# Down-projection weights: low parts formed by a negated ScalarE copy and an accumulating GpSimd DMA

A Trainium2 kernel in raw Bass, reviewed for correctness before it was run.

## The reference

~~~python
import jax, jax.numpy as jnp
from jax import lax
import numpy as np
D_MODEL = 1024
BATCH = 1
SEQ = 512
DEPTH = 1
D_PLE = 256
HEAD_DIM = 64
ROPE_DIM = HEAD_DIM // 4
ROPE_THETA = 500000.0
N_HEADS_A = 8
N_HEADS_B = 8
WIDTH_A = N_HEADS_A * HEAD_DIM
WIDTH_B = N_HEADS_B * HEAD_DIM
N_IDX_HEADS = 8
IDX_DIM = 64
TOPK_MAX = 256
Q_BLOCK = 128
EPS = 1e-6
NEG = -1e30
SPLITS = (WIDTH_A, HEAD_DIM, HEAD_DIM, WIDTH_A,
          N_IDX_HEADS * IDX_DIM, IDX_DIM, N_IDX_HEADS,
          WIDTH_B, WIDTH_B, WIDTH_B, N_HEADS_B, WIDTH_B)
D_IN = sum(SPLITS)
def _offsets():
    offs, acc = [], 0
    for w in SPLITS[:-1]:
        acc += w
        offs.append(acc)
    return offs
def rmsnorm(x, g):
    xf = x.astype(jnp.float32)
    y = xf * lax.rsqrt(jnp.mean(xf * xf, axis=-1, keepdims=True) + EPS) * g.astype(jnp.float32)
    return y.astype(x.dtype)
def partial_rope(x, pos):
    half = ROPE_DIM // 2
    freqs = ROPE_THETA ** (-jnp.arange(half, dtype=jnp.float32) / half)
    ang = pos.astype(jnp.float32)[:, None] * freqs[None, :]
    cos = jnp.cos(ang)[None, :, None, :]
    sin = jnp.sin(ang)[None, :, None, :]
    x1 = x[..., :half].astype(jnp.float32)
    x2 = x[..., half:ROPE_DIM].astype(jnp.float32)
    rot = jnp.concatenate([x1 * cos - x2 * sin, x2 * cos + x1 * sin], axis=-1).astype(x.dtype)
    return jnp.concatenate([rot, x[..., ROPE_DIM:]], axis=-1)
def to_blocks(t):
    B, S = t.shape[:2]
    t = t.reshape((B, S // Q_BLOCK, Q_BLOCK) + t.shape[2:])
    return jnp.moveaxis(t, 1, 0)
def from_blocks(t):
    t = jnp.moveaxis(t, 0, 1)
    return t.reshape((t.shape[0], t.shape[1] * t.shape[2]) + t.shape[3:])
def dsa_branch(qa, ka, va, qi, ki, wi):
    B, S = ka.shape[:2]
    topk = min(TOPK_MAX, S // 4)
    nb = S // Q_BLOCK
    key_pos = jnp.arange(S)
    scale = HEAD_DIM ** -0.5
    def block(args):
        blk, q_blk, qi_blk, wi_blk = args
        q_pos = blk * Q_BLOCK + jnp.arange(Q_BLOCK)
        causal = key_pos[None, :] <= q_pos[:, None]
        dots = jnp.einsum('bqhd,bsd->bqhs', qi_blk, ki)
        score = jnp.einsum('bqhs,bqh->bqs', jax.nn.relu(dots).astype(jnp.float32),
                           wi_blk.astype(jnp.float32))
        score = jnp.where(causal[None], score, -jnp.inf)
        _, sel = lax.top_k(score, topk)
        k_sel = jax.vmap(lambda k, i: k[i])(ka, sel)
        v_sel = jax.vmap(lambda v, i: v[i])(va, sel)
        logits = jnp.einsum('bqhd,bqkd->bhqk', q_blk, k_sel).astype(jnp.float32) * scale
        valid = sel <= q_pos[None, :, None]
        logits = jnp.where(valid[:, None], logits, NEG)
        probs = jax.nn.softmax(logits, axis=-1).astype(v_sel.dtype)
        return jnp.einsum('bhqk,bqkd->bqhd', probs, v_sel)
    out = lax.map(block, (jnp.arange(nb), to_blocks(qa), to_blocks(qi), to_blocks(wi)))
    return from_blocks(out)
def fox_branch(qb, kb, vb, log_f):
    B, S = qb.shape[:2]
    nb = S // Q_BLOCK
    key_pos = jnp.arange(S)
    scale = HEAD_DIM ** -0.5
    c = jnp.cumsum(log_f, axis=1)
    c_k = jnp.transpose(c, (0, 2, 1))
    def block(args):
        blk, q_blk, cq_blk = args
        q_pos = blk * Q_BLOCK + jnp.arange(Q_BLOCK)
        causal = key_pos[None, :] <= q_pos[:, None]
        logits = jnp.einsum('bqhd,bshd->bhqs', q_blk, kb).astype(jnp.float32) * scale
        logits = logits + jnp.transpose(cq_blk, (0, 2, 1))[..., None] - c_k[:, :, None, :]
        logits = jnp.where(causal[None, None], logits, NEG)
        probs = jax.nn.softmax(logits, axis=-1).astype(vb.dtype)
        return jnp.einsum('bhqs,bshd->bqhd', probs, vb)
    out = lax.map(block, (jnp.arange(nb), to_blocks(qb), to_blocks(c)))
    return from_blocks(out)
def first_inputs(seed: int = 0) -> dict:
    key = jax.random.key(seed)
    ks = jax.random.split(key, 14)
    f32 = jnp.float32
    nrm = lambda k, shape, fan_in: jax.random.normal(k, shape, f32) * (fan_in ** -0.5)
    x = jax.random.normal(ks[0], (BATCH, SEQ, D_MODEL), f32)
    p = jax.random.normal(ks[1], (DEPTH, BATCH, SEQ, D_PLE), f32)
    w_in = nrm(ks[2], (DEPTH, D_MODEL, D_IN), D_MODEL)
    b_forget = jax.random.uniform(ks[3], (DEPTH, N_HEADS_B), f32, 1.0, 5.0)
    w_branch_a = nrm(ks[4], (DEPTH, WIDTH_A, D_MODEL), WIDTH_A)
    w_branch_b = nrm(ks[5], (DEPTH, WIDTH_B, D_MODEL), WIDTH_B)
    w_merge = nrm(ks[6], (DEPTH, D_MODEL, 2 * D_MODEL), D_MODEL)
    w_out = nrm(ks[7], (DEPTH, D_MODEL, D_MODEL), D_MODEL)
    g_pre = 1.0 + 0.02 * jax.random.normal(ks[8], (DEPTH, D_MODEL), f32)
    g_post = 1.0 + 0.02 * jax.random.normal(ks[9], (DEPTH, D_MODEL), f32)
    w_ple = nrm(ks[10], (DEPTH, D_PLE, D_MODEL), D_PLE)
    w_ple_gate = nrm(ks[11], (DEPTH, D_MODEL, D_MODEL), D_MODEL)
    g_ple = 1.0 + 0.02 * jax.random.normal(ks[12], (DEPTH, D_MODEL), f32)
    return {"x": x, "p": p, "w_in": w_in, "b_forget": b_forget,
            "w_branch_a": w_branch_a, "w_branch_b": w_branch_b, "w_merge": w_merge,
            "w_out": w_out, "g_pre": g_pre, "g_post": g_post, "w_ple": w_ple,
            "w_ple_gate": w_ple_gate, "g_ple": g_ple}
def first_block(x, p, w_in, b_forget, w_branch_a, w_branch_b, w_merge, w_out,
              g_pre, g_post, w_ple, w_ple_gate, g_ple):
    B, S, _ = x.shape
    pos = jnp.arange(S)
    offs = _offsets()
    idx_scale = (N_IDX_HEADS ** -0.5) * (IDX_DIM ** -0.5)
    for i in range(DEPTH):
        h = rmsnorm(x, g_pre[i])
        proj = h @ w_in[i]
        (qa, ka, va, gate_a, qi, ki, wi, qb, kb, vb, fb, gate_b) = jnp.split(proj, offs, axis=-1)
        qa = partial_rope(qa.reshape(B, S, N_HEADS_A, HEAD_DIM), pos)
        ka = partial_rope(ka.reshape(B, S, 1, HEAD_DIM), pos).reshape(B, S, HEAD_DIM)
        qi = partial_rope(qi.reshape(B, S, N_IDX_HEADS, IDX_DIM), pos)
        ki = partial_rope(ki.reshape(B, S, 1, IDX_DIM), pos).reshape(B, S, IDX_DIM)
        wi = wi * idx_scale
        att_a = dsa_branch(qa, ka, va, qi, ki, wi).reshape(B, S, WIDTH_A)
        y_a = (att_a * jax.nn.silu(gate_a)) @ w_branch_a[i]
        log_f = jax.nn.log_sigmoid(fb.astype(jnp.float32) + b_forget[i].astype(jnp.float32))
        att_b = fox_branch(qb.reshape(B, S, N_HEADS_B, HEAD_DIM),
                           kb.reshape(B, S, N_HEADS_B, HEAD_DIM),
                           vb.reshape(B, S, N_HEADS_B, HEAD_DIM), log_f).reshape(B, S, WIDTH_B)
        y_b = (att_b * jax.nn.silu(gate_b)) @ w_branch_b[i]
        m_a, m_b = jnp.split(jax.nn.sigmoid(h @ w_merge[i]), 2, axis=-1)
        out = (m_a * y_a + m_b * y_b) @ w_out[i]
        x = x + rmsnorm(out, g_post[i])
        e = p[i] @ w_ple[i]
        gate = jax.nn.sigmoid(x @ w_ple_gate[i])
        x = x + rmsnorm(gate * e, g_ple[i])
    return x
ROPE_THETA_2 = 10000.0
BLOCK = 128
SWA_HEADS = 8
SWA_KV_HEADS = 2
SWA_GROUP = SWA_HEADS // SWA_KV_HEADS
WINDOW = 128
MLA_HEADS = 8
MLA_NOPE_DIM = 64
MLA_ROPE_DIM = 32
MLA_V_DIM = 64
MLA_QK_DIM = MLA_NOPE_DIM + MLA_ROPE_DIM
Q_LORA_RANK = 384
KV_LORA_RANK = 256
D_FF = -(-8 * D_MODEL // (3 * 256)) * 256
IN_SIZES = [
    SWA_HEADS * HEAD_DIM,
    SWA_KV_HEADS * HEAD_DIM,
    SWA_KV_HEADS * HEAD_DIM,
    Q_LORA_RANK,
    KV_LORA_RANK,
    MLA_ROPE_DIM,
    D_MODEL,
    D_MODEL,
]
IN_WIDTH = int(sum(IN_SIZES))
IN_OFFSETS = [int(v) for v in np.cumsum(IN_SIZES)[:-1]]
def rmsnorm_2(x, g):
    xf = x.astype(jnp.float32)
    xf = xf * lax.rsqrt(jnp.mean(xf * xf, axis=-1, keepdims=True) + EPS)
    return (xf * g.astype(jnp.float32)).astype(x.dtype)
def rope_tables(seq, dim):
    inv = ROPE_THETA_2 ** (-jnp.arange(0, dim, 2, dtype=jnp.float32) / dim)
    ang = jnp.arange(seq, dtype=jnp.float32)[:, None] * inv[None, :]
    return jnp.cos(ang)[:, None, :], jnp.sin(ang)[:, None, :]
def apply_rope(x, cos, sin):
    xf = x.astype(jnp.float32)
    x1, x2 = jnp.split(xf, 2, axis=-1)
    out = jnp.concatenate([x1 * cos - x2 * sin, x2 * cos + x1 * sin], axis=-1)
    return out.astype(x.dtype)
def swa_sink_attention(q, k, v, sinks):
    B, S = q.shape[0], q.shape[1]
    nb = S // BLOCK
    qb = q.reshape(B, nb, BLOCK, SWA_KV_HEADS, SWA_GROUP, HEAD_DIM)
    def band(t):
        tp = jnp.pad(t, ((0, 0), (BLOCK, 0), (0, 0), (0, 0)))
        tb = tp.reshape(B, nb + 1, BLOCK, SWA_KV_HEADS, HEAD_DIM)
        return jnp.concatenate([tb[:, :-1], tb[:, 1:]], axis=2)
    kw, vw = band(k), band(v)
    s = jnp.einsum('bnqhgd,bnkhd->bnhgqk', qb, kw,
                   preferred_element_type=jnp.float32) * (HEAD_DIM ** -0.5)
    qi = jnp.arange(BLOCK)[:, None]
    kj = jnp.arange(2 * BLOCK)[None, :]
    diff = qi - kj + BLOCK
    band_ok = (diff >= 0) & (diff < WINDOW)
    kpos = jnp.arange(nb)[:, None] * BLOCK + kj - BLOCK
    mask = band_ok[None] & (kpos >= 0)[:, None, :]
    s = jnp.where(mask[None, :, None, None], s, -jnp.inf)
    sink = sinks.astype(jnp.float32).reshape(1, 1, SWA_KV_HEADS, SWA_GROUP, 1, 1)
    m = jnp.maximum(jnp.max(s, axis=-1, keepdims=True), sink)
    p = jnp.exp(s - m)
    denom = jnp.sum(p, axis=-1, keepdims=True) + jnp.exp(sink - m)
    p = (p / denom).astype(v.dtype)
    o = jnp.einsum('bnhgqk,bnkhd->bnqhgd', p, vw)
    return o.reshape(B, S, SWA_HEADS * HEAD_DIM)
def mla_attention(q_nope, q_rope, k_nope, k_rope, v):
    B, S = q_nope.shape[0], q_nope.shape[1]
    nb = S // BLOCK
    scale = MLA_QK_DIM ** -0.5
    kpos = jnp.arange(S)
    def to_blocks(t):
        return jnp.moveaxis(t.reshape(B, nb, BLOCK, *t.shape[2:]), 1, 0)
    def one_block(args):
        qn, qr, n = args
        s = (jnp.einsum('bqhd,bkhd->bhqk', qn, k_nope, preferred_element_type=jnp.float32)
             + jnp.einsum('bqhr,bkr->bhqk', qr, k_rope, preferred_element_type=jnp.float32)) * scale
        qpos = n * BLOCK + jnp.arange(BLOCK)
        causal = kpos[None, :] <= qpos[:, None]
        s = jnp.where(causal[None, None], s, -jnp.inf)
        p = jax.nn.softmax(s, axis=-1).astype(v.dtype)
        return jnp.einsum('bhqk,bkhd->bqhd', p, v)
    o = lax.map(one_block, (to_blocks(q_nope), to_blocks(q_rope), jnp.arange(nb)))
    return jnp.moveaxis(o, 0, 1).reshape(B, S, MLA_HEADS * MLA_V_DIM)
def second_inputs(seed: int = 0) -> dict:
    key = jax.random.key(seed)
    ks = jax.random.split(key, 17)
    f32 = jnp.float32
    def w(k, shape, fan_in):
        return jax.random.normal(k, shape, f32) * (fan_in ** -0.5)
    def gain(k, shape):
        return 1.0 + 0.02 * jax.random.normal(k, shape, f32)
    L = DEPTH
    return {
        "x": jax.random.normal(ks[0], (BATCH, SEQ, D_MODEL), f32),
        "mix_norm_g": gain(ks[1], (L, D_MODEL)),
        "w_in": w(ks[2], (L, D_MODEL, IN_WIDTH), D_MODEL),
        "swa_sinks": 0.5 * jax.random.normal(ks[3], (L, SWA_HEADS), f32),
        "q_norm_g": gain(ks[4], (L, Q_LORA_RANK)),
        "w_uq": w(ks[5], (L, Q_LORA_RANK, MLA_HEADS * MLA_QK_DIM), Q_LORA_RANK),
        "kv_norm_g": gain(ks[6], (L, KV_LORA_RANK)),
        "w_ukv": w(ks[7], (L, KV_LORA_RANK, MLA_HEADS * (MLA_NOPE_DIM + MLA_V_DIM)), KV_LORA_RANK),
        "w_o_swa": w(ks[8], (L, SWA_HEADS * HEAD_DIM, D_MODEL), SWA_HEADS * HEAD_DIM),
        "w_o_mla": w(ks[9], (L, MLA_HEADS * MLA_V_DIM, D_MODEL), MLA_HEADS * MLA_V_DIM),
        "w_out": w(ks[10], (L, D_MODEL, D_MODEL), D_MODEL),
        "ffn_norm_g": gain(ks[11], (L, D_MODEL)),
        "w_gate": w(ks[12], (L, D_MODEL, D_FF), D_MODEL),
        "w_up": w(ks[13], (L, D_MODEL, D_FF), D_MODEL),
        "w_down": w(ks[14], (L, D_FF, D_MODEL), D_FF),
        "final_norm_g": gain(ks[15], (D_MODEL,)),
    }
def second_block(x, mix_norm_g, w_in, swa_sinks, q_norm_g, w_uq, kv_norm_g, w_ukv,
              w_o_swa, w_o_mla, w_out, ffn_norm_g, w_gate, w_up, w_down, final_norm_g):
    B, S = x.shape[0], x.shape[1]
    cos_a, sin_a = rope_tables(S, HEAD_DIM)
    cos_b, sin_b = rope_tables(S, MLA_ROPE_DIM)
    for l in range(DEPTH):
        h = rmsnorm_2(x, mix_norm_g[l])
        proj = h @ w_in[l]
        qa, ka, va, q_lat, kv_lat, k_r, g_a, g_b = jnp.split(proj, IN_OFFSETS, axis=-1)
        qa = apply_rope(qa.reshape(B, S, SWA_HEADS, HEAD_DIM), cos_a, sin_a)
        ka = apply_rope(ka.reshape(B, S, SWA_KV_HEADS, HEAD_DIM), cos_a, sin_a)
        va = va.reshape(B, S, SWA_KV_HEADS, HEAD_DIM)
        o_a = swa_sink_attention(qa, ka, va, swa_sinks[l])
        cq = rmsnorm_2(q_lat, q_norm_g[l])
        qb = (cq @ w_uq[l]).reshape(B, S, MLA_HEADS, MLA_QK_DIM)
        q_nope, q_rope = jnp.split(qb, [MLA_NOPE_DIM], axis=-1)
        q_rope = apply_rope(q_rope, cos_b, sin_b)
        ckv = rmsnorm_2(kv_lat, kv_norm_g[l])
        kvb = (ckv @ w_ukv[l]).reshape(B, S, MLA_HEADS, MLA_NOPE_DIM + MLA_V_DIM)
        k_nope, vb = jnp.split(kvb, [MLA_NOPE_DIM], axis=-1)
        k_rope = apply_rope(k_r[:, :, None, :], cos_b, sin_b)[:, :, 0, :]
        o_b = mla_attention(q_nope, q_rope, k_nope, k_rope, vb)
        y = jax.nn.sigmoid(g_a) * (o_a @ w_o_swa[l]) + jax.nn.sigmoid(g_b) * (o_b @ w_o_mla[l])
        x = x + y @ w_out[l]
        h = rmsnorm_2(x, ffn_norm_g[l])
        x = x + (jax.nn.silu(h @ w_gate[l]) * (h @ w_up[l])) @ w_down[l]
    return rmsnorm_2(x, final_norm_g)
def setup_inputs(seed=0):
    out = dict(first_inputs(seed))
    for name, value in second_inputs(seed + 1).items():
        if name != "x":
            out[name + "_2"] = value
    return out
def reference(
    x, p, w_in, b_forget, w_branch_a, w_branch_b, w_merge, w_out, g_pre, g_post, w_ple,
    w_ple_gate, g_ple, mix_norm_g_2, w_in_2, swa_sinks_2, q_norm_g_2, w_uq_2, kv_norm_g_2,
    w_ukv_2, w_o_swa_2, w_o_mla_2, w_out_2, ffn_norm_g_2, w_gate_2, w_up_2, w_down_2,
    final_norm_g_2,
):
    x = first_block(
        x, p, w_in, b_forget, w_branch_a, w_branch_b, w_merge, w_out, g_pre, g_post, w_ple,
        w_ple_gate, g_ple,
    )
    return second_block(
        x, mix_norm_g_2, w_in_2, swa_sinks_2, q_norm_g_2, w_uq_2, kv_norm_g_2, w_ukv_2,
        w_o_swa_2, w_o_mla_2, w_out_2, ffn_norm_g_2, w_gate_2, w_up_2, w_down_2, final_norm_g_2,
    )
_drawn_inputs = setup_inputs
def setup_inputs(seed=0):
    import zlib
    import numpy as np
    out = dict(_drawn_inputs(seed))
    spreads = {}
    factors = {'g_post': 4.427,
     'g_ple': 4.707,
     'mix_norm_g_2': 8.0,
     'swa_sinks_2': 182.463,
     'q_norm_g_2': 8.0,
     'kv_norm_g_2': 8.0,
     'ffn_norm_g_2': 5.708,
     'final_norm_g_2': 23.931}
    for name, (base, spread) in spreads.items():
        noise = np.random.default_rng([zlib.crc32(name.encode()), seed]).standard_normal(out[name].shape)
        drawn = base * np.exp(spread * noise) if base else spread * noise
        out[name] = __import__('jax').numpy.asarray(drawn.astype(out[name].dtype))
    for name, factor in factors.items():
        out[name] = (out[name] * factor).astype(out[name].dtype)
    return out
~~~

## The kernel before

This version passed the check below.

Parts that the change does not touch are left out, as marked.

~~~python
from contextlib import ExitStack
import numpy as np
import concourse.bass as bass
from concourse import mybir
F32 = mybir.dt.float32
F32R = mybir.dt.float32r
BF16 = mybir.dt.bfloat16
ALU = mybir.AluOpType
ACT = mybir.ActivationFunctionType
P = 128
S = 512
NB = S // P
D = 1024
KD = D // P
DH = 64
H = 8
WA = H * DH
TOPK = min(256, S // 4)
EPS = 1e-6
NEG = -1e30
TAKEN = -3e38
D_PLE = 256
QR, KVR, MR = 384, 256, 32
MQK = DH + MR
DFF = 2816
CH = 2048
O_QA, O_KA, O_GA, O_QI, O_KI = 0, 512, 640, 1152, 1664
O_QB, O_KB, O_VB, O_FB, O_GB = 1736, 2248, 2760, 3272, 3280
O2_Q, O2_KV, O2_QL, O2_KVL, O2_GA, O2_GB = 0, 512, 768, 1152, 1440, 2464
SM_W = 208
SM_KI, SM_WI, SM_FB, SM_KA, SM_VA = 0, 64, 72, 80, 144
_C = {}
# ... lines 33 to 37 left out
CST_W = _at
GV = {"pre": 0, "post": 8, "ple": 16, "mix": 24, "ffn": 32, "q": 40, "kv": 43}
GV_W = 45
X_PIECES = ((0, 1), (1, 2), (2, 4), (4, 6), (6, 8))
W_PIECES = ((0, 1), (1, 2), (2, 4), (4, 6), (6, 8))
WARM = 10
ROUNDED, REST = 0, 1
# ... lines 45 to 77 left out
def turned_angles():
    f = np.float32
    freqs = f(10000.0) ** (-np.arange(0, 64, 2, dtype=f) / f(64))
    ang = (np.arange(S).astype(f)[None, :] * np.tile(freqs.astype(f), 4)[:, None]).astype(f)
# ... lines 82 to 137 left out
CHUNKS, UNITS = plan_weights()
BY_DVE = [UNITS["ga"][0] + 1, UNITS["gb"][0] + 1, UNITS["pg0"][0], UNITS["sq"][0] + 1, UNITS["skv"][0],
          UNITS["kvl"][0], UNITS["kvl"][0] + 1, UNITS["ukv"][0]]
LAST_OF = {f + n - 1: name for name, (f, n, _, _) in UNITS.items()}
# ... lines 142 to 153 left out
ATT = {n: Attn(n, i, k) for i, (n, k) in enumerate((("fox", causal_keys), ("dsa", causal_keys),
                                                    ("swa", band_keys), ("mla", causal_keys)))}
NU = NB * H
SIDE = {"fox": ("ga", "qa"), "dsa": ("m0", "m1"), "swa": ("n0", "n1"), "mla": ("n2", "n3")}
# ... lines 158 to 161 left out
SIDE_ALL, SIDE_FROM = 32, 2
SIDE_NEXT = {"fox": 38, "dsa": 38, "swa": 36, "mla": 38}
SIDE_FIRST = {"fox": 8, "dsa": 8, "swa": 10, "mla": 8}
SIDE_TAIL = {"fox": ((29, 2),), "dsa": ((29, 2),), "swa": ((25, 1), (35, 2)), "mla": ((30, 1), (35, 1))}
SIDE_HI = {"fox": (20, 27), "dsa": (20, 27), "swa": (16, 24), "mla": (20, 27)}
SIDE_LO = {"fox": ((20, 21, 22, 23), (27, 28, 29, 30)), "dsa": ((20, 21, 22, 23), (27, 28, 29, 30)),
# ... lines 168 to 175 left out
PAIR_HI_AT, PAIR_LO_AT = {6: 2, 14: 3}, {6: 2, 14: 3}
ROUNDS_KA, ROUNDS_PAIR, ROUNDS_VB, ROUNDS_NEXT = 2, 7, 1, 1
PT_W = NB * (NB + 1)
RING = 5
LAG_R, LAG_T, LAG_HI, LAG_LO, LAG_PV = 2, 4, 4, 5, 8
# ... lines 181 to 231 left out
USE = plan_banks()
def build(nc, dram, out):
    ctx = ExitStack()
    with ctx:
        def sb(name, shape, dt=F32):
            return ctx.enter_context(nc.sbuf_tensor(name, shape, dt))
        def sem(name):
            return ctx.enter_context(nc.semaphore(name))
        def place(name, offset, shape, dt=F32):
            with ExitStack() as st:
                if offset:
                    st.enter_context(nc.sbuf_tensor("below_" + name, [P, int(offset * 256)], F32))
                return st.enter_context(nc.sbuf_tensor(name, shape, dt))
# ... lines 245 to 339 left out
        NF = DFF // P
# ... lines 341 to 350 left out
        bank = [ctx.enter_context(nc.psum_tensor(f"bank{i}", [P, S], F32)) for i in range(8)]
# ... lines 352 to 364 left out
        cum_rounded = sem("cum_rounded")
        logf_ready, cum_stored = sem("logf_ready"), sem("cum_stored")
        cum_landed = [sem(f"cum_landed{i}") for i in range(2)]
        lf_in, lf_ln = sem("lf_in"), sem("lf_ln")
        relued = sem("relued")
        qb_scaled = sem("qb_scaled")
        biased, exped = sem("biased"), sem("exped")
        u_mul, u_hi_ready, u_lo_ready = sem("u_mul"), sem("u_hi_ready"), sem("u_lo_ready")
        gate_ready = sem("gate_ready")
        split_hi, split_lo, v_lo_ready = sem("split_hi"), sem("split_lo"), sem("v_lo_ready")
        row_inv, scaled, sinked, p_hi = sem("row_inv"), sem("scaled"), sem("sinked"), sem("p_hi")
        pair_hi_ready, pair_lo_ready = sem("pair_hi_ready"), sem("pair_lo_ready")
        head_landed = [sem(f"head_landed{i}") for i in range(2)]
        mla_hi_ready, mla_lo_ready = sem("mla_hi_ready"), sem("mla_lo_ready")
        x_back, x_stored = sem("x_back"), sem("x_stored")
        sg_ready, z_ready = sem("sg_ready"), sem("z_ready")
        p_hi_ready, p_lo_ready = sem("p_hi_ready"), sem("p_lo_ready")
        x_new, y_ready = sem("x_new"), sem("y_ready")
        ql_sq, ql_r, ql_scaled = sem("ql_sq"), sem("ql_r"), sem("ql_scaled")
        c_hi_ready, c_lo_ready = sem("c_hi_ready"), sem("c_lo_ready")
        kr_split, q_roped = sem("kr_split"), sem("q_roped")
        ff_act, ff_prod, ff_hi, ff_lo = sem("ff_act"), sem("ff_prod"), sem("ff_hi"), sem("ff_lo")
        fin_ready, fin_sq, fin_rms, stored = sem("fin_ready"), sem("fin_sq"), sem("fin_rms"), sem("stored")
        fin_bias, fin_inv = sem("fin_bias"), sem("fin_inv")
        half_scaled = [sem(f"half_scaled{i}") for i in range(2)]
        dve_step, act_step = sem("dve_step"), sem("act_step")
        first_half_hi = sem("first_half_hi")
        last_gate, last_y, last_square = sem("last_gate"), sem("last_y"), sem("last_square")
        rows_moved = sem("rows_moved")
        rot_landed, q_hi_moved, q_lo_moved = sem("rot_landed"), sem("q_hi_moved"), sem("q_lo_moved")
        x_dram = nc.dram_tensor("x_scratch", (P, KD * S), F32, kind="Internal").ap()
        cum_dram = nc.dram_tensor("cum_scratch", (H, S), F32, kind="Internal").ap()
        def pair_hi(part, j):
            return ((tQ, tK), (oddQ, oddK))[j % 2][part][:, :].bitcast(F32R)
        def pair_lo(part, j):
            return (qbT, kbT)[part][:, j, :].bitcast(F32R)
        def att_done(name):
            b, n = USE[name + ".o"][H - 1]
            return emptied[b], n + 1
        def wait_filled(eng, stage, i):
            b, n = USE[stage][i]
            eng.wait_ge(filled[b], n + 1)
        def wait_emptied(eng, stage, i):
            b, n = USE[stage][i]
            eng.wait_ge(emptied[b], n + 1)
        def bank_of(stage, i):
            return bank[USE[stage][i][0]]
        def empties(ins, stage, i):
            ins.then_inc(emptied[USE[stage][i][0]], 1)
        def wait_used(eng, c):
            if c in LAST_OF:
                wait_filled(eng, LAST_OF[c], len(USE[LAST_OF[c]]) - 1)
            else:
                eng.wait_ge(w_used, sum(1 for i in range(c + 1) if i not in LAST_OF))
        def p_place(a, h, kb, b):
            if a.keys is band_keys:
                return 2 * NB * (h % 2) + kb + b
            return NB * kb + b if h % 2 == 0 else NB * NB - (NB + 1) * kb + b
        def p_order(a, h, b):
            k0, k1 = a.keys(b)
            return sorted(range(k0, k1), key=lambda kb: p_place(a, h, kb, b))
        def p_views(a, i, pt, part):
            h, b = a.units[i]
            at = [p_place(a, h, kb, b) for kb in p_order(a, h, b)]
            step = at[1] - at[0] if len(at) > 1 else 1
            return pt[:, part, at[0]:at[-1] + 1:step, :]
        def t_view(a, i):
            h, b = a.units[i]
            n = (a.keys(b)[1] - a.keys(b)[0]) * P
            return bank_of(a.name + ".t", i)[:, 0:n].rearrange("p (k q) -> p k q", q=P)
        def rows_of(h, half):
            return slice(DH // 2 * (h % 4), DH // 2 * (h % 4 + 1)), 2 * (h // 4) + half
        def qi_step(buf, k):
            return buf[:, k // 4, 512 * (k % 4):512 * (k % 4) + 512]
        def qi_ready(eng, part_, k):
            steps_ready, chunks_ready = ((qi_hi, w_hi_ready), (qi_lo, w_lo_ready))[part_]
            if k % 4 == 3:
                eng.wait_ge(chunks_ready, k // 4 + 1)
            else:
                eng.wait_ge(steps_ready, 3 * (k // 4) + k % 4 + 1)
        def qi_done(ins, part_, k):
            steps_ready, chunks_ready = ((qi_hi, w_hi_ready), (qi_lo, w_lo_ready))[part_]
            ins.then_inc(chunks_ready if k % 4 == 3 else steps_ready, 1)
        def summed(n, j):
            return 8 * (n - 1) + j - (1 if n > 3 or j == 8 and n == 3 else 0)
        def w_view(buf, c):
            per, n, _, _ = CHUNKS[c]
            return buf[:, c % 2, 0:per * n].rearrange("p (k n) -> p k n", n=n)
        landed, total = [], [0, 0]
        for c, (per, _, ps, _) in enumerate(CHUNKS):
            total[c % 2] += sum(16 * (per if heads > 1 else 1) for _, _, _, _, _, heads in ps) if c >= 2 else 0
            landed.append(total[c % 2])
        block = ctx.enter_context(nc.Block())
        @block.sync
        def _(sp_):
            sp_.dma_start(gv[:], dram["gains"]).then_inc(gains_landed, 16)
            xv = dram["xT"].rearrange("(k p) t -> p k t", p=P)
            def load(c):
                if c >= 2:
                    sp_.wait_ge(w_hi_ready, c - 1)
                    sp_.wait_ge(w_lo_ready, c - 1)
                per, n, ps, _ = CHUNKS[c]
                v = w_view(w_raw, c)
                for arr, r0, c0, w, off, heads in ps:
                    if heads > 1:
                        for k in range(per):
                            rows = dram[arr][0, r0 + k * P:r0 + (k + 1) * P, :].rearrange("p (h d) -> p h d", h=heads)
                            sp_.dma_start(v[:, k, :].rearrange("p (h d) -> p h d", h=heads),
                                          rows[:, :, c0:c0 + w]).then_inc(w_landed[c % 2], 16)
                        continue
                    src = dram[arr][0, r0:r0 + per * P, c0:c0 + w].rearrange("(k p) n -> p k n", p=P)
                    sp_.dma_start(v[:, :, off:off + w], src).then_inc(w_landed[c % 2], 16)
            def load_cum(h):
                sp_.dma_start(cB[:, h % 2, :], cum_dram[h:h + 1, :].broadcast_to([P, S])).then_inc(cum_landed[h % 2], 16)
            def stack_head(h):
                sp_.wait_ge(pair_hi_ready, 2 * (h // 2) + 2)
                sp_.wait_ge(pair_lo_ready, 2 * (h // 2) + 2)
                r = slice(DH * (h % 2), DH * (h % 2) + DH)
                hi, lo = ([f(p, h // 2)[r, :] for p in range(2)] for f in (pair_hi, pair_lo))
                for dst, top, bottom in ((fQ[:, h % 2, :], hi[0], lo[0]), (fK[:, h % 2, 0, :], hi[1], hi[1]),
                                         (fK[:, h % 2, 1, :], lo[1], lo[1])):
                    sp_.dma_start(dst[0:DH].bitcast(F32), top.bitcast(F32)).then_inc(head_landed[h % 2], 16)
                    sp_.dma_start(dst[DH:P].bitcast(F32), bottom.bitcast(F32)).then_inc(head_landed[h % 2], 16)
            arr, _, c0, w, _, _ = CHUNKS[0][2][0]
            for i in range(len(X_PIECES)):
                a, b = X_PIECES[i]
                sp_.dma_start(xT[:, a:b, :], xv[:, a:b, :]).then_inc(x_landed[i], 16)
                a, b = W_PIECES[i]
                src = dram[arr][0, a * P:b * P, c0:c0 + w].rearrange("(k p) n -> p k n", p=P)
                dst = w_raw[:, a // 4, 512 * (a % 4):512 * (a % 4) + 512 * (b - a)]
                sp_.dma_start(dst.rearrange("p (k n) -> p k n", n=w), src).then_inc(qi_landed[i], 16)
            sp_.dma_start(bfg[:], dram["b_forget"].broadcast_to([P, H])).then_inc(small_landed, 16)
# ... lines 497 to 540 left out
        def _(pool):
            pool.memset(ones[:], 1.0).then_inc(ones_ready, 1)
            next_chunk = [2]
            pool.wait_ge(w_lo_ready, 2)
            def lo_through(c_end):
                for c in range(next_chunk[0], min(c_end + 1, len(CHUNKS))):
                    n = CHUNKS[c][0] * CHUNKS[c][1]
                    if c == UNITS["pg0"][0] + 1:
                        pool.wait_ge(x_new, 5)
                    if c == UNITS["sq"][0] + 1:
                        pool.wait_ge(w_landed[c % 2], landed[c])
                        wait_used(pool, c - 2)
                        for q in range(2):
                            at = slice(q * n // 4, (q + 1) * n // 4)
                            if q == 1:
                                pool.wait_ge(y_ready, 8)
                            ins = pool.tensor_copy(w_hi[:, c % 2, at], w_raw[:, c % 2, at])
                        ins.then_inc(first_half_hi, 1)
                    if c in BY_DVE:
                        pool.wait_ge(w_lo_ready, c + 1)
                        next_chunk[0] = c + 1
                        continue
                    pool.wait_ge(w_hi_ready, c + 1)
                    pool.tensor_tensor(out=w_lo[:, c % 2, 0:n], in0=w_raw[:, c % 2, 0:n],
                                       in1=w_hi[:, c % 2, 0:n].bitcast(F32), op=ALU.subtract).then_inc(w_lo_ready, 1)
                    next_chunk[0] = c + 1
            for u, t, c in (("qb", qbT, UNITS["kb"][0] + 1), ("kb", kbT, UNITS["vb"][0])):
                lo_through(c)
                wait_emptied(pool, "norm1", 1)
                for j in range(NB):
                    wait_emptied(pool, u, j)
                    pool.tensor_tensor(out=t[:, j, :], in0=t[:, j, :], in1=rB[:], op=ALU.mult).then_inc(qb_scaled, 1)
            def lo_quarter(c, q):
                n = CHUNKS[c][0] * CHUNKS[c][1] // 4
                at = slice(q * n, q * n + n)
                if q == 0:
                    pool.wait_ge(w_hi_ready, c + 1)
                ins = pool.tensor_tensor(out=w_lo[:, c % 2, at], in0=w_raw[:, c % 2, at],
                                         in1=w_hi[:, c % 2, at].bitcast(F32), op=ALU.subtract)
                if q == 3:
                    ins.then_inc(w_lo_ready, 1)
                    next_chunk[0] = c + 1
            def scale_rows(name, sc_):
                a = ATT[name]
                for i in range(NU):
                    h, b = a.units[i]
                    n = (a.keys(b)[1] - a.keys(b)[0]) * P
                    pool.wait_ge(row_inv, a.index * NU + i + 1)
                    s = sc_[:, i % RING, 0:n]
                    pool.tensor_scalar(s, s, rsum[:, i:i + 1], 1.0, ALU.mult, ALU.mult).then_inc(scaled, 1)
                    if name == "fox" and i in PAIR_LO_AT:
                        split_pair(PAIR_LO_AT[i])
# ... lines 593 to 595 left out
                    if name == "mla" and b >= NB - 2 and h + 2 < H:
                        pool.wait_ge(scaled, a.index * NU + i + 1)
                        split_head(h + 2, (b - NB + 2,))
            def split_pair(j):
                for p, t in enumerate((qbT, kbT)):
                    pool.wait_ge(pair_hi_ready, 2 * j + p + 1)
                    pool.tensor_tensor(out=pair_lo(p, j), in0=t[:, j, :], in1=pair_hi(p, j).bitcast(F32),
                                       op=ALU.subtract).then_inc(pair_lo_ready, 1)
            def split_head(h, parts=(0, 1)):
                for p in parts:
                    t, m_, n = ((mqT, mQ, MQK), (mkT, mK, DH))[p]
                    pool.wait_ge(mla_hi_ready, 2 * h + p + 1)
                    pool.tensor_tensor(out=m_[0:n, h % 2, 1, :], in0=t[0:n, h, :],
                                       in1=m_[0:n, h % 2, 0, :].bitcast(F32), op=ALU.subtract).then_inc(mla_lo_ready, 1)
                    pool.wait_ge(mla_lo_ready, 2 * h + p + 1)
            lo_through(UNITS["vb"][0] + 1)
            pool.wait_ge(qb_scaled, 8)
            split_pair(0)
            lo_through(UNITS["ga"][0])
            split_pair(1)
            lo_through(UNITS["ga"][0] + 1)
            scale_rows("fox", sp)
            lo_through(UNITS["m0"][0] + 1)
            scale_rows("dsa", sp)
            lo_through(UNITS["n0"][0] + 1)
            scale_rows("swa", sc2)
            lo_through(UNITS["n2"][0])
            split_head(0)
            lo_through(UNITS["n2"][0] + 1)
            split_head(1)
            scale_rows("mla", sc2)
            lo_through(len(CHUNKS) - 1)
        @block.scalar
        def _(act):
            nxt = [2]
            def hi_through(c_end):
                for c in range(nxt[0], min(c_end + 1, len(CHUNKS))):
                    n = CHUNKS[c][0] * CHUNKS[c][1]
                    act.wait_ge(w_landed[c % 2], landed[c])
                    if c >= 2:
                        wait_used(act, c - 2)
                    act.activation(w_hi[:, c % 2, 0:n], w_raw[:, c % 2, 0:n], ACT.Copy).then_inc(w_hi_ready, 1)
                    nxt[0] = c + 1
            def ahead(unit):
                first, n, _, _ = UNITS[unit]
                hi_through(first + n)
            def evac(stage, i, dst, src=None, scale=1.0):
                wait_filled(act, stage, i)
                src = bank_of(stage, i)[:] if src is None else src
                empties(act.activation(dst, src, ACT.Copy, scale=scale), stage, i)
            def square(n, j, src):
                if summed(n, j) >= 2:
                    act.wait_ge(sum_ready, summed(n, j - 1))
                act.activation(sq[:, j % 2, :], src, ACT.Square).then_inc(sq_ready, 1)
            def rms(n):
                wait_filled(act, f"norm{n}", 0)
                empties(act.activation(rT[:], bank_of(f"norm{n}", 0)[:, 0:NB], ACT.Sqrt, scale=1.0 / D, bias=EPS),
                        f"norm{n}", 0)
            def hi_half(c, q):
                n = CHUNKS[c][0] * CHUNKS[c][1] // 2
                at = slice(q * n, q * n + n)
                if q == 0:
                    act.wait_ge(w_landed[c % 2], landed[c])
                    wait_used(act, c - 2)
                ins = act.activation(w_hi[:, c % 2, at], w_raw[:, c % 2, at], ACT.Copy)
                if q == 1:
                    ins.then_inc(w_hi_ready, 1)
                    nxt[0] = c + 1
                elif c in BY_DVE:
                    ins.then_inc(first_half_hi, 1)
# ... lines 666 to 673 left out
            def split_head(h):
                if h >= 2:
                    wait_filled(act, "mla.l", NB * (h - 1) - 1)
                for t, m_, n in ((mqT, mQ, MQK), (mkT, mK, DH)):
                    act.activation(m_[0:n, h % 2, 0, :], t[0:n, h, :], ACT.Copy).then_inc(mla_hi_ready, 1)
            def exps(name, sc_, pt, rows):
                a = ATT[name]
                scale = MQK ** -0.5 if name == "mla" else DH ** -0.5
                for i in range(NU + LAG_PV + 1):
                    if i > LAG_PV and (i - LAG_PV) % NB == 0:
# ... lines 684 to 686 left out
                        wait_filled(act, name + ".o", h)
                        act.activation(rows[:, :], bank_of(name + ".o", h)[DH:P, :], ACT.Copy).then_inc(rows_moved, 1)
                    if LAG_HI <= i < NU + LAG_HI:
                        u = i - LAG_HI
                        if u % NB == 0 and u >= 2 * NB:
                            wait_filled(act, name + ".o", u // NB - 2)
                        wait_filled(act, name + ".t", u)
                        act.activation(p_views(a, u, pt, 0), t_view(a, u), ACT.Copy).then_inc(p_hi, 1)
                    if 0 <= i < NU:
                        h, b = a.units[i]
# ... lines 697 to 715 left out
            def split_high(tm_, st, n_roped):
                act.wait_ge(roped, n_roped)
                for b in range(NB):
                    act.activation(st[:, b, :, 0:DH], tm_[:, b, :].rearrange("p (h d) -> p h d", h=H),
                                   ACT.Copy).then_inc(split_hi, 1)
            def once_high(dst, src):
                act.activation(dst, src, ACT.Copy).then_inc(split_hi, 1)
            def twice_high(dst, src):
                for c in range(2):
                    act.activation(dst[:, :, c * DH:(c + 1) * DH], src, ACT.Copy).then_inc(split_hi, 1)
            act.wait_ge(ones_ready, 1)
            act.activation(qs[:, 0, 0:1], ones[:, 0:1], ACT.Square)
            act.wait_ge(gains_landed, 16)
            for j in range(KD + 1):
                if j < KD:
                    act.wait_ge(x_landed[piece_of(X_PIECES, j)], 16)
                    act.activation(aH[:, j, :], xT[:, j, :], ACT.Copy, scale=gv[:, GV["pre"] + j:GV["pre"] + j + 1]).then_inc(a_hi_ready, 1)
                    act.wait_ge(qi_landed[piece_of(W_PIECES, j)], 16)
                    qi_done(act.activation(qi_step(w_hi, j), qi_step(w_raw, j), ACT.Copy), 0, j)
# ... lines 735 to 749 left out
            act.wait_ge(cst_landed, 32)
            act.activation(cum_table[:], tab("cum")[:, 3 * P:], ACT.Copy).then_inc(cum_rounded, 1)
            act.wait_ge(lf_in, 1)
            act.activation(lf[:, 1, :], lf[:, 1, :], ACT.Exp).then_inc(act_step, 1)
# ... lines 754 to 774 left out
            for b in range(NB):
                wait_filled(act, "vb", b)
                act.activation(vbS[:, b, :, 0, :], bank_of("vb", b)[:].rearrange("p (h d) -> p h d", h=H), ACT.Copy,
                               scale=rT[:, b:b + 1]).then_inc(split_hi, 1)
            for q in range(2):
                hi_half(UNITS["ga"][0] + 1, q)
# ... lines 781 to 791 left out
            for i in range(8):
                act.wait_ge(u_mul, i + 1)
                act.activation(uH[:, i, :], tmp[:, i % 2, :], ACT.Copy).then_inc(u_hi_ready, 1)
                if i == 3:
                    hi_through(UNITS["m2"][0] + 1)
# ... lines 797 to 806 left out
            def sums_high(base, y, z_hi, next_y, next_w):
                for t in range(KD):
# ... lines 809 to 812 left out
                    act.wait_ge(z_ready, base + t + 1)
                    act.activation(z_hi[t], y[:, t, :], ACT.Copy).then_inc(u_hi_ready, 1)
            sums_high(0, yA, z_hi1, "yb1", "wo0")
            for j in range(2):
                act.wait_ge(p_landed, 16)
                act.activation(pH[:, j, :], pr[:, j, :], ACT.Copy).then_inc(p_hi_ready, 1)
            for n in range(2):
                ahead(f"wo{n}")
# ... lines 821 to 830 left out
            for j in range(KD):
                act.wait_ge(x_new, j + 1)
                act.activation(aH[:, j, :], xT[:, j, :], ACT.Copy).then_inc(a_hi_ready, 1)
                if j == 1:
                    for i in range(NB):
# ... lines 836 to 864 left out
            for j in range(KD):
                act.wait_ge(x_new, 8 + j + 1)
                act.activation(aH[:, j, :], xT[:, j, :], ACT.Copy, scale=gv[:, GV["mix"] + j:GV["mix"] + j + 1]).then_inc(a_hi_ready, 1)
                square(4, j, xT[:, j, :])
            for q in range(2):
# ... lines 870 to 883 left out
            def move_high(at, to):
                act.wait_ge(split_hi, 5 * NB + 1)
                for h, half in moves[at:to]:
                    r, t = rows_of(h, half)
                    act.activation(sqS[DH // 2 * half:DH // 2 * (half + 1), h, :], qH[r, t, :].bitcast(F32), ACT.Copy).then_inc(q_hi_moved, 1)
            move_high(0, 8)
            act.wait_ge(roped, 6 + NB)
# ... lines 891 to 894 left out
            for n, (u, t, w) in enumerate((("ql", ql, QR), ("kvl", kvl, KVR))):
# ... lines 896 to 911 left out
                act.wait_ge(ql_sq, 4 * n + 4)
                act.activation(qs[:, n, 4:8], qs[:, n, 0:4], ACT.Sqrt, scale=1.0 / w, bias=EPS).then_inc(ql_r, 1)
            hi_through(UNITS["n0"][0] + 1)
            for stage, tiles, dst, g, base in (("t.cq", 3, cqH, "q", 0), ("t.ck", 2, ckH, "kv", 3)):
                for j in range(tiles):
                    wait_filled(act, stage, j)
                    act.activation(dst[:, j, :], bank_of(stage, j)[:], ACT.Copy,
                                   scale=gv[:, GV[g] + j:GV[g] + j + 1]).then_inc(c_hi_ready, 1)
            exps("swa", sc2, pT2, low_rows2)
            wait_emptied(act, "swa.t", NU - 1)
# ... lines 922 to 925 left out
            def values_high(b):
                wait_filled(act, "ukv", b)
                act.activation(mvS[:, b, :, 0, :], bank_of("ukv", b)[:].rearrange("p (h d) -> p h d", h=H),
                               ACT.Copy).then_inc(split_hi, 1)
            ahead("uqn")
            for j in range(NB):
# ... lines 932 to 954 left out
            for i in range(8):
                o = (oA, oB)[i // 4]
                act.wait_ge(*att_done("swa" if i < 4 else "mla"))
                act.activation(uH2[:, i, :], o[:, i % 4, :], ACT.Copy).then_inc(u_hi_ready, 1)
                if i == 3:
                    ahead("za0")
# ... lines 961 to 964 left out
            for j in range(KD):
                if j % 4 == 0:
                    ahead(f"wp{j // 4}")
                wait_emptied(act, f"wp{j // 4}", j % 4)
                act.activation(aH[:, j, :], xT[:, j, :], ACT.Copy, scale=gv[:, GV["ffn"] + j:GV["ffn"] + j + 1]).then_inc(a_hi_ready, 1)
                square(5, j, xT[:, j, :])
            hi_through(UNITS["f0"][0] + 1)
            rms(5)
            for f in range(DFF // 256):
# ... lines 974 to 977 left out
                for j in range(2):
                    t = 2 * f + j
                    act.wait_ge(ff_prod, t + 1)
                    act.activation(fH[:, t, :], fg[:, j, :], ACT.Copy).then_inc(ff_hi, 1)
            hi_through(len(CHUNKS) - 1)
            for b in range(NB):
                for half in range(2):
                    i = 2 * b + half
                    wait_filled(act, "down", i)
                    act.activation(sq[:, half, :], bank_of("down", i)[:], ACT.Square,
                                   accum_out=qs[:, half, b:b + 1]).then_inc(fin_sq, 1)
# ... lines 989 to 993 left out
                act.wait_ge(fin_ready, b + 1)
                act.activation(xr[:, b, 0:S], xr[:, b, 0:S], ACT.Copy, scale=qs[:, 1, 4 + b:5 + b]).then_inc(half_scaled[0], 1)
        @block.vector
        def _(dve):
# ... lines 998 to 1008 left out
            def add_sq(n, j):
# ... lines 1010 to 1014 left out
                else:
                    dve.wait_ge(sum_ready, summed(n, j))
                    dve.tensor_tensor(out=ssum[:], in0=ssum[:], in1=sq[:, j % 2, :], op=ALU.add).then_inc(sum_ready, 1)
            def rms(n, meanwhile=None):
                wait_emptied(dve, f"norm{n}", 0)
# ... lines 1020 to 1033 left out
            def rope_halves(x1, x2, cos, sin, t0, t1):
# ... lines 1035 to 1038 left out
                dve.tensor_tensor(out=x1, in0=x1, in1=t0, op=ALU.subtract)
                dve.tensor_tensor(out=x2, in0=x2, in1=t1, op=ALU.add).then_inc(roped, 1)
                ropes[0] += 1
                dve.wait_ge(roped, ropes[0])
# ... lines 1043 to 1115 left out
            def low_half(c, q):
                n = CHUNKS[c][0] * CHUNKS[c][1] // 2
                at = slice(q * n, q * n + n)
                if q == 0:
                    dve.wait_ge(w_lo_ready, c)
                    dve.wait_ge(first_half_hi, BY_DVE.index(c) + 1)
                else:
                    dve.wait_ge(w_hi_ready, c + 1)
                ins = dve.tensor_tensor(out=w_lo[:, c % 2, at], in0=w_raw[:, c % 2, at],
                                        in1=w_hi[:, c % 2, at].bitcast(F32), op=ALU.subtract)
                if q == 1:
                    ins.then_inc(w_lo_ready, 1)
            def split_low(tm_, st):
                for b in range(NB):
# ... lines 1130 to 1139 left out
            def blend(base, names, y, part, z_hi, z_lo, gates):
# ... lines 1141 to 1144 left out
                for half in range(2):
# ... lines 1146 to 1151 left out
                    for j in range(NB):
# ... lines 1153 to 1157 left out
                        dve.tensor_tensor(out=y[:, t, :], in0=y[:, t, :], in1=part[:, t % 2, :],
                                          op=ALU.add).then_inc(z_ready, 1)
                        if j >= 1:
                            low(t - 1)
# ... lines 1162 to 1290 left out
            def residual(n, gname, after, gnext):
                for j in range(9):
                    if j < 8:
# ... lines 1294 to 1302 left out
                        dve.tensor_tensor(out=xT[:, j, :], in0=xT[:, j, :], in1=tmp[:, j % 2, :],
                                          op=ALU.add).then_inc(x_new, 1)
                    if j >= 1:
                        low_x(n, j - 1, gnext)
# ... lines 1307 to 1464 left out
            for b in range(NB):
                dve.wait_ge(fin_sq, 2 * b + 1)
                dve.tensor_scalar(qs[:, 0, 4 + b:5 + b], qs[:, 0, b:b + 1], 1.0 / D, EPS,
                                  ALU.mult, ALU.add).then_inc(fin_bias, 1)
                mult(xr[:, b, low_at], bank_of("down", 2 * b)[:], gfin[:, low_at]).then_inc(fin_ready, 1)
                dve.wait_ge(fin_rms, b + 1)
                dve.reciprocal(qs[:, 1, 4 + b:5 + b], rT[:, b:b + 1]).then_inc(fin_inv, 1)
# ... lines 1472 to 1475 left out
        def _(pe):
# ... lines 1477 to 1497 left out
            def part(unit, c, j, in_hi, in_lo, token_major, in_ready, k_first, k0, k1, turn=(ROUNDED, REST)):
                first, n_chunks, total, n = UNITS[unit]
                if k0 == 0 and j == 0 and ROUNDED in turn:
                    pe.wait_ge(w_hi_ready, c + 1)
                    pe.wait_ge(w_lo_ready, c + 1)
                if c == first and k0 == 0 and ROUNDED in turn:
                    open_bank(unit, j)
# ... lines 1505 to 1780 left out
                return ((q[:, 0, qs_], k[:, 0, ks_]), (q[:, 0, qs_], k[:, 1, ks_]), (q[:, 1, qs_], k[:, 0, ks_]))
            attention("mla", mla_scores,
                      lambda h, kb: mvS[:, kb, h, :, :], sc2, pT2, "ukv")
            for n, u in enumerate(("za0", "zb0", "za1", "zb1")):
                gemm(u, uH2, uL2, False, u_from(None, 16 + 4 * (n % 2)), k_first=4 * (n % 2))
            for n in range(2):
                gemm(f"wp{n}", z_hi, z_lo, False, u_from(None, 24))
            first = UNITS["f0"][0]
            for k in range(CHUNKS[first][0]):
                for j in range(NB):
                    part("f0", first, j, aH, aL, False, a_ready(3), 0, k, k + 1)
            norm(5)
            for j in range(NB):
                part("f0", first + 1, j, aH, aL, False, a_ready(3), 0, 0, CHUNKS[first + 1][0])
                if j == 1:
                    spread(5)
            for f in range(1, DFF // 256):
                gemm(f"f{f}", aH, aL, False)
            for i in (4, 5, 6, 7, 0, 1, 2, 3):
                b, half = i // 2, i % 2
                o = open_bank("down", i)
                for j in range(4):
                    pe.matmul(o[:, j * P:(j + 1) * P], xT[:, 4 * half + j, b * P:(b + 1) * P], ident[:], start=(j == 0), stop=False,
                              is_transpose=True, skip_group_check=True)
            first, n_chunks, _, _ = UNITS["down"]
            for c in range(first, first + n_chunks):
                pe.wait_ge(w_hi_ready, c + 1)
                pe.wait_ge(w_lo_ready, c + 1)
                wh, wl = w_view(w_hi, c), w_view(w_lo, c)
                pe.wait_ge(ff_lo, min(2 * (c - first) + 2, NF))
                per = CHUNKS[c][0]
                for i in range(8):
                    b, half = i // 2, i % 2
                    tok, col = slice(b * P, (b + 1) * P), slice(512 * half, 512 * half + 512)
                    for k in range(per):
                        kk = (c - first) * per + k
                        for m, (l, r) in enumerate(((fH, wh), (fH, wl), (fL, wh))):
                            ins = pe.matmul(bank_of("down", i)[:], l[:, kk, tok], r[:, k, col],
                                            start=False, stop=(kk == NF - 1 and m == 2), skip_group_check=True)
                    if c == first + n_chunks - 1:
                        fills(ins, "down", i)
                if c != first + n_chunks - 1:
                    ins.then_inc(w_used, 1)
NAMES = ["w_in", "w_branch_a", "w_branch_b", "w_merge", "w_out", "w_ple", "w_ple_gate", "b_forget",
         "w_in_2", "swa_sinks_2", "w_uq_2", "w_ukv_2", "w_o_swa_2", "w_o_mla_2", "w_out_2", "w_gate_2",
         "w_up_2", "w_down_2"]
def kernel(**inputs):
    import concourse.bacc as bacc
    from concourse.bass_utils import run_bass_kernel_spmd
    order = ["g_pre", "g_post", "g_ple", "mix_norm_g_2", "ffn_norm_g_2", "q_norm_g_2", "kv_norm_g_2"]
    arrays = {n: np.ascontiguousarray(inputs[n]) for n in NAMES}
    arrays["gains"] = np.ascontiguousarray(
        np.concatenate([np.asarray(inputs[n]).reshape(-1, P).T for n in order], axis=1))
    arrays["final_norm_g_2"] = np.ascontiguousarray(np.asarray(inputs["final_norm_g_2"]).reshape(1, D))
    arrays["xT"] = np.ascontiguousarray(np.asarray(inputs["x"])[0].T)
# ... lines 1836 to 1840 left out
    dram = {n: nc.dram_tensor(f"in_{n}", a.shape, mybir.dt.from_np(a.dtype), kind="ExternalInput").ap()
            for n, a in arrays.items()}
    out = nc.dram_tensor("out_x", (1, S, D), F32, kind="ExternalOutput").ap()
# ... lines 1844 to 1847 left out
~~~

## The change

The last matrix product needs each weight chunk as a rounded part `w_hi` and a remainder `w_lo`. For the `down` chunks the GpSimd subtract is replaced. ScalarE writes `-w_hi` into `w_lo` straight after rounding, and a DMA issued from the GpSimd queue adds `w_raw` onto it. Two new semaphores, `turned_ready` and `down_lo`, carry the handoffs, and `lo_wait` lets the loader and TensorE select the right semaphore for each chunk. This moves the elementwise work of the tail off the GpSimd cores.

~~~diff
--- before.py
+++ after.py
@@ -388,8 +388,9 @@
         fin_bias, fin_inv = sem("fin_bias"), sem("fin_inv")
         half_scaled = [sem(f"half_scaled{i}") for i in range(2)]
         dve_step, act_step = sem("dve_step"), sem("act_step")
         first_half_hi = sem("first_half_hi")
+        turned_ready, down_lo = sem("turned_ready"), sem("down_lo")
         last_gate, last_y, last_square = sem("last_gate"), sem("last_y"), sem("last_square")
         rows_moved = sem("rows_moved")
         rot_landed, q_hi_moved, q_lo_moved = sem("rot_landed"), sem("q_hi_moved"), sem("q_lo_moved")
         x_dram = nc.dram_tensor("x_scratch", (P, KD * S), F32, kind="Internal").ap()
@@ -453,17 +454,23 @@
         landed, total = [], [0, 0]
         for c, (per, _, ps, _) in enumerate(CHUNKS):
             total[c % 2] += sum(16 * (per if heads > 1 else 1) for _, _, _, _, _, heads in ps) if c >= 2 else 0
             landed.append(total[c % 2])
+        d_first = UNITS["down"][0]
+        def lo_wait(eng, c):
+            if c < d_first:
+                eng.wait_ge(w_lo_ready, c + 1)
+            else:
+                eng.wait_ge(down_lo, 16 * (c - d_first + 1))
         block = ctx.enter_context(nc.Block())
         @block.sync
         def _(sp_):
             sp_.dma_start(gv[:], dram["gains"]).then_inc(gains_landed, 16)
             xv = dram["xT"].rearrange("(k p) t -> p k t", p=P)
             def load(c):
                 if c >= 2:
                     sp_.wait_ge(w_hi_ready, c - 1)
-                    sp_.wait_ge(w_lo_ready, c - 1)
+                    lo_wait(sp_, c - 2)
                 per, n, ps, _ = CHUNKS[c]
                 v = w_view(w_raw, c)
                 for arr, r0, c0, w, off, heads in ps:
                     if heads > 1:
@@ -623,9 +630,15 @@
             split_head(0)
             lo_through(UNITS["n2"][0] + 1)
             split_head(1)
             scale_rows("mla", sc2)
-            lo_through(len(CHUNKS) - 1)
+            lo_through(d_first - 1)
+            for c in range(d_first, len(CHUNKS)):
+                n = CHUNKS[c][0] * CHUNKS[c][1]
+                pool.wait_ge(turned_ready, c - d_first + 1)
+                if c > d_first:
+                    pool.wait_ge(down_lo, 16 * (c - d_first))
+                pool.dma_start(w_lo[:, c % 2, 0:n], w_raw[:, c % 2, 0:n], accum_op=ALU.add).then_inc(down_lo, 16)
         @block.scalar
         def _(act):
             nxt = [2]
             def hi_through(c_end):
@@ -634,8 +647,12 @@
                     act.wait_ge(w_landed[c % 2], landed[c])
                     if c >= 2:
                         wait_used(act, c - 2)
                     act.activation(w_hi[:, c % 2, 0:n], w_raw[:, c % 2, 0:n], ACT.Copy).then_inc(w_hi_ready, 1)
+                    if c >= d_first:
+                        act.wait_ge(w_hi_ready, c + 1)
+                        act.activation(w_lo[:, c % 2, 0:n], w_hi[:, c % 2, 0:n].bitcast(F32), ACT.Copy,
+                                       scale=-1.0).then_inc(turned_ready, 1)
                     nxt[0] = c + 1
             def ahead(unit):
                 first, n, _, _ = UNITS[unit]
                 hi_through(first + n)
@@ -1804,9 +1821,9 @@
                               is_transpose=True, skip_group_check=True)
             first, n_chunks, _, _ = UNITS["down"]
             for c in range(first, first + n_chunks):
                 pe.wait_ge(w_hi_ready, c + 1)
-                pe.wait_ge(w_lo_ready, c + 1)
+                lo_wait(pe, c)
                 wh, wl = w_view(w_hi, c), w_view(w_lo, c)
                 pe.wait_ge(ff_lo, min(2 * (c - first) + 2, NF))
                 per = CHUNKS[c][0]
                 for i in range(8):
~~~

## The check

The check is the build for the chip, then a run in the instruction-level simulator with its race detector on. The run must end, and the outputs must be finite and agree with the reference within bounds. The ways it can end:

A. it passes
B. a data race: two accesses to the same memory (SBUF, PSUM or DRAM) that nothing orders, a PSUM bank conflict among them
C. a semaphore race: a wait that different increments can meet, or an increment or clear that is not ordered with a wait and can change what the wait sees
D. deadlock or hang: instructions wait on each other for ever, whether the build finds the cycle, the simulator stops, or the run times out
E. NaN or inf turns up in an output or on the way
F. wrong values: finite, but they differ from the reference by more than the check allows
G. a read of memory that was never written or still holds another tile's data, or an access out of bounds
H. the build refuses the kernel: no space, an operand or instruction that the hardware rules do not allow, or a check of the builder such as low-precision accumulation
I. the chip stops the program with an error

## The review, before the run

**The `w_lo` slot, ScalarE write.** The new writer is `act.activation(w_lo[:, c % 2, 0:n], w_hi[...].bitcast(F32), ACT.Copy, scale=-1.0)`. Earlier in the same trip ScalarE runs `wait_used(act, c - 2)`, so TensorE has finished with chunk c-2. TensorE began that chunk only after its low part was complete. The older write by GpSimd or DMA is therefore ordered before this one through TensorE. The read of `w_hi` follows `act.wait_ge(w_hi_ready, c + 1)`, which closes the same-engine read after write.

**The `w_lo` slot, accumulating DMA.** The DMA reads and rewrites `w_lo`. It is issued after `pool.wait_ge(turned_ready, c - d_first + 1)`, and ScalarE raises `turned_ready` once per down chunk. The first down chunk goes through `hi_through` even if it is reached early by `ahead` on the last `f` unit. `BY_DVE` holds no down chunk, and none is seen going to `hi_half`. TensorE reads after `lo_wait(pe, c)`.

**`w_raw` reuse.** The DMA also reads `w_raw`. `load(c)` waits for `w_hi_ready >= c-1` and `lo_wait(sp_, c - 2)`. For c = `d_first` and `d_first + 1` this is still `w_lo_ready >= c-1`. From `d_first + 2` it is `down_lo >= 16*(c-2-d_first+1)`, the DMA that read that slot. The landing of `w_raw` reaches GpSimd through ScalarE's `w_landed` wait.

**Counts.** DFF/128 = 22 row tiles. With `CH` = 2048 and 1024 columns, that should give two tiles per chunk and 11 chunks. `turned_ready` ends at 11 and `down_lo` at 176. Before each later DMA, `pool.wait_ge(down_lo, 16 * (c - d_first))` leaves one DMA in flight, so completions of two cannot mix. `w_lo_ready` now stops at `d_first`. Its visible users beyond that point, the loader and the down loop, were both moved. `part`, `low_half` and the `BY_DVE` wait concern earlier chunks.

**Progress.** ScalarE's chunk c needs TensorE done with c-2. That needs DMA c-2, which needs only `turned_ready` for c-2 and the DMA before it. GpSimd finishes `lo_through(d_first - 1)` first, and the inputs of that call do not depend on down results. No cycle appears. A hidden wait on a high `w_lo_ready` value would hang, but none is visible.

**Initialisation and shape.** ScalarE fills exactly `0:n` before the add. Source and destination are both 128 partitions by a contiguous n. No element is named twice.

**Numerics.** `-w_hi` is already rounded, so the copy is exact. `w_raw - w_hi` is exact in fp32 before the final rounding, so the result should equal the old subtract. The exception would be a DMA that rounds the source before adding: the remainder would become zero and only the `wl` term of the product would be lost.

**Least trusted place.** This is `pool.dma_start(w_lo[...], w_raw[...], accum_op=ALU.add)`. The `.bitcast(F32)` on `w_hi` shows it is float32r, and `w_lo` is very likely the same, while `w_raw` is float32. The Trainium skill ("DMA: Bandwidth & Descriptors") says a float32r destination always counts as a cast, and that both cast and accumulate belong to the GpSimd queue. The issuing engine is therefore right, and the page describes accumulation into SBUF as well.

Whether both may be combined in one DMA is not stated. The same page gives 2048 elements as the limit of the DMA add unit; a row of 2048 would just meet it. The descriptor scratch in SBUF must also still be reserved, since no earlier GpSimd DMA is visible. The construction of `nc` is hidden. A refusal by the builder is the main alternative to a pass.

**Semaphore budget.** Two more semaphores against the 256 on the core, of which some are reserved, look affordable.

Chances: A 60%, B 4%, C 2%, D 6%, E 1%, F 9%, G 2%, H 15%, I 1%.

Forecast: A

## The result

The version passed the check. It also gave the right result on a Trainium2 chip.

## An earlier try

An earlier version of this change failed with a semaphore race:

~~~text
SemaphoreRace: Pool (I-1035) increments semaphore 205:down_lo from 16 to 32 and is not ordered after SP (I-445)'s wait for it >= 16, which can be met by Pool (I-1033) (incremented it to 16) and also by this update: on hardware the wait may pass after either.
~~~

From that version to this one:

~~~diff
--- before.py
+++ after.py
@@ -629,18 +629,20 @@
             lo_through(UNITS["n2"][0])
             split_head(0)
             lo_through(UNITS["n2"][0] + 1)
             split_head(1)
             scale_rows("mla", sc2)
             lo_through(d_first - 1)
             for c in range(d_first, len(CHUNKS)):
                 n = CHUNKS[c][0] * CHUNKS[c][1]
                 pool.wait_ge(turned_ready, c - d_first + 1)
+                if c > d_first:
+                    pool.wait_ge(down_lo, 16 * (c - d_first))
                 pool.dma_start(w_lo[:, c % 2, 0:n], w_raw[:, c % 2, 0:n], accum_op=ALU.add).then_inc(down_lo, 16)
         @block.scalar
         def _(act):
             nxt = [2]
             def hi_through(c_end):
                 for c in range(nxt[0], min(c_end + 1, len(CHUNKS))):
                     n = CHUNKS[c][0] * CHUNKS[c][1]
                     act.wait_ge(w_landed[c % 2], landed[c])
                     if c >= 2:
~~~

## Which parts matter

Each of these was run through the same check:

- the change without its part at lines 627 to 627 (from `lo_through(len(CHUNKS) - 1)`) of the kernel before: failed with a data race ("RaceCondition: Single-core race (core 0) / WRITE(w_lo) without proper synchronization with prior op WRITE(w_lo) which is Activation instruction #821, but this WRITE is only synchronized with Activation instructions through #820. / Prior Instruction I-2768 : ACT Activation wait:S[w_hi_ready]>=86 out=[dt.float32r@w_lo_set+2048:[[4096, 128], [1, 2048]]] in=[dt.float32@w_hi_set+2048:[[4096, 128], [1, 2048]], 0, -1, 0] func=ActivationFunctionType.Copy  update:S[turned_ready]++1")

## Why

**Completion counts on `down_lo`.** This is the place the runs decide. In the earlier try GpSimd issued each accumulating DMA after `pool.wait_ge(turned_ready, c - d_first + 1)` alone.

The DMA of chunk `d_first` takes `down_lo` from 0 to 16, and that of `d_first + 1` takes it from 16 to 32. The loader's `load(d_first + 2)` calls `lo_wait(sp_, c - 2)`, which waits for 16. `turned_ready` reaching 2 needs ScalarE, the load of that chunk and the release of chunk `d_first - 1`. None of these waits for the first DMA, so both DMAs could be in flight and either could meet the wait. The tool reported exactly this: an increment "from 16 to 32" not ordered after SP's wait ">= 16".

The Trainium skill's page on DMA says that up to 16 engines post their increments separately, so a mixed total of 16 proves neither transfer complete. The loader could then have overwritten a `w_raw` slot still being read. TensorE could have read an unfinished `w_lo`.

The present version adds `pool.wait_ge(down_lo, 16 * (c - d_first))` for `c > d_first`. A DMA is issued only after every earlier one has delivered all 16, so each multiple of 16 has one meaning. That line and its `if c > d_first:` are the only difference between the failing try and this one.

**Two writers of `w_lo`.** ScalarE writes `-w_hi`, then the DMA adds `w_raw`. Their order is `then_inc(turned_ready, 1)` on the ScalarE instruction and the matching GpSimd wait.

With `lo_through(len(CHUNKS) - 1)` left in place of the DMA loop, GpSimd's subtract waits only for `w_hi_ready`. The rounding copy raises that semaphore before the negated copy runs. The tool found the write to `w_lo` synchronized through #820, while the prior write was #821. The printed `w_hi_ready>=86` gives c = 85, an odd chunk, which agrees with the offset of 2048. So the negated copy cannot stand beside the old GpSimd subtract as it is written, and this version stops that path at `lo_through(d_first - 1)`.

**Reuse of the slots.** ScalarE overwrites `w_lo` only after `wait_used(act, c - 2)`, so TensorE has finished that slot. TensorE had itself waited for the slot's low part, so the older writer has finished too. The negated copy reads `w_hi` behind `act.wait_ge(w_hi_ready, c + 1)`; the printed instruction carries that wait.

The loader passes `lo_wait(sp_, c - 2)` before it refills `w_raw`. For `load(d_first + 1)` it still needs `w_lo_ready >= d_first`, which is the final value once GpSimd stops at `d_first - 1`. Leaving the old `w_lo_ready` wait in the loader or in TensorE's down loop would ask for a value that never comes; not run.

**Dtype and size.** The tool prints `w_lo` as float32r. By the skill's DMA page such a destination always casts, and both cast and accumulate belong to GpSimd. The build accepted the two together. The printed row of 2048 elements stays at the stated limit of the DMA add unit.

**Not settled.** No run isolates whether the DMA adds before it rounds. The margin of the numeric check is not shown, so the result alone does not prove that `w_lo` is bit-equal to the old subtract. No run removes the `w_hi_ready` wait or either `lo_wait`.

## On a chip

A simulator pass leaves open how the real DMA rounds when it accumulates into a float32r destination, and how the completions of its engines interleave in time; nothing shown settles the first, and for the second the kernel relies on the `down_lo` waits for full counts. The version did give the right result on a Trainium2 chip, but the number of runs and the margin are not shown.

## The review in hindsight

The forecast was right. The deciding step was the reading of `pool.wait_ge(down_lo, 16 * (c - d_first))`: it "leaves one DMA in flight, so completions of two cannot mix". The earlier try without that line failed because the tool found such mixing possible, so the review named the line on which the result turned.

The ordering of the two `w_lo` writers through `turned_ready` was also closed correctly, and the run with the old GpSimd line in place of the DMA loop shows that a GpSimd write that waits only for `w_hi_ready` races with the negated copy. No run drops the `turned_ready` wait from the DMA itself.

The least trusted place, an accumulating DMA into float32r, was a fair doubt. The tool text later printed `w_lo` as float32r, and the build accepted it. The review's warning about rounding before the add remains open, since no run separates it.

## What to carry to other kernels

When several DMAs add to one completion semaphore, check that a wait for 16·k cannot be met by increments of a later DMA; two things to look for are a hold on the next DMA until the earlier full count has arrived, or a separate semaphore for each in-flight slot. When work moves from one engine to another, check that the old path stops exactly where the new one starts. A wait on a semaphore raised by an earlier instruction of an engine does not cover the instruction that follows it.
